# A change to a kernel

A Trainium2 kernel in Tile for eight cores. Each change is traced through the code before it is run; then its result is given, and at the end why.

## The reference

~~~python
import math
import jax, jax.numpy as jnp
from jax import lax
import numpy as np
D_MODEL = 1024
BATCH = 1
SEQ = 2048
DEPTH = 1
CHUNK = 64
Q_BLOCK = 128
HEAD_DIM = 64
D_MIX = D_MODEL
A_HEADS = 8
A_WIDTH = A_HEADS * HEAD_DIM
A_KV_DIM = HEAD_DIM
IDX_HEADS = 4
IDX_DIM = 64
TOPK_MAX = 256
B_HEADS = 8
B_KV_HEADS = 2
B_GROUP = B_HEADS // B_KV_HEADS
B_WIDTH = B_HEADS * HEAD_DIM
WINDOW = 128
WIN_CHUNKS = WINDOW // CHUNK
N_ALIBI = A_HEADS + B_HEADS
ALPHA = (2 * DEPTH) ** 0.25
BETA = (8 * DEPTH) ** -0.25
LN_EPS = 1e-5
SPLITS = (A_WIDTH, A_KV_DIM, A_KV_DIM, A_WIDTH, IDX_HEADS * IDX_DIM, IDX_DIM, IDX_HEADS,
          B_WIDTH, B_KV_HEADS * HEAD_DIM, B_KV_HEADS * HEAD_DIM, B_WIDTH)
IN_COLS = sum(SPLITS)
V_SLICES = (2, 9)
kernel_name = "hybrid_dsa_swa_sink_deepnorm"
def alibi_slopes(n):
    return np.array([2.0 ** (-8.0 * (i + 1) / n) for i in range(n)], dtype=np.float32)
def layer_norm(x, g, b):
    xf = x.astype(jnp.float32)
    mu = jnp.mean(xf, axis=-1, keepdims=True)
    var = jnp.mean(jnp.square(xf - mu), axis=-1, keepdims=True)
    y = (xf - mu) * lax.rsqrt(var + LN_EPS)
    return (y * g.astype(jnp.float32) + b.astype(jnp.float32)).astype(x.dtype)
def sparse_indexed_attention(qa, ka, va, qi, ki, wi, slopes):
    bn, L, _ = qa.shape
    k_top = min(TOPK_MAX, L // 4)
    n_blk = L // Q_BLOCK
    q_b = qa.reshape(bn, n_blk, Q_BLOCK, A_HEADS, HEAD_DIM).transpose(1, 0, 2, 3, 4)
    qi_b = qi.reshape(bn, n_blk, Q_BLOCK, IDX_HEADS, IDX_DIM).transpose(1, 0, 2, 3, 4)
    w_b = wi.reshape(bn, n_blk, Q_BLOCK, IDX_HEADS).transpose(1, 0, 2, 3)
    key_chunk = jnp.arange(L) // CHUNK
    idx_scale = IDX_HEADS ** -0.5 * IDX_DIM ** -0.5
    attn_scale = HEAD_DIM ** -0.5
    slopes = jnp.asarray(slopes)
    def one_block(args):
        blk, q_blk, qi_blk, w_blk = args
        t = blk * Q_BLOCK + jnp.arange(Q_BLOCK)
        t_chunk = t // CHUNK
        dots = jnp.einsum('bqhd,bsd->bqhs', qi_blk, ki).astype(jnp.float32)
        score = jnp.einsum('bqh,bqhs->bqs', w_blk.astype(jnp.float32) * idx_scale,
                           jax.nn.relu(dots))
        visible = key_chunk[None, :] <= t_chunk[:, None]
        score = jnp.where(visible[None], score, -jnp.inf)
        _, idx = lax.top_k(score, k_top)
        k_sel = jax.vmap(lambda kk, ii: kk[ii])(ka, idx)
        v_sel = jax.vmap(lambda vv, ii: vv[ii])(va, idx)
        logits = jnp.einsum('bqhd,bqkd->bqhk', q_blk, k_sel).astype(jnp.float32) * attn_scale
        dist = jnp.abs(t[None, :, None] - idx).astype(jnp.float32)
        logits = logits - slopes[None, None, :, None] * dist[:, :, None, :]
        valid = (idx // CHUNK) <= t_chunk[None, :, None]
        logits = jnp.where(valid[:, :, None, :], logits, -jnp.inf)
        p = jax.nn.softmax(logits, axis=-1).astype(v_sel.dtype)
        return jnp.einsum('bqhk,bqkd->bqhd', p, v_sel)
    out = lax.map(one_block, (jnp.arange(n_blk), q_b, qi_b, w_b))
    return out.transpose(1, 0, 2, 3, 4).reshape(bn, L, A_WIDTH)
def sink_window_attention(qb, kb, vb, sinks, slopes):
    bn, L, _ = qb.shape
    nc = L // CHUNK
    q = qb.reshape(bn, nc, CHUNK, B_KV_HEADS, B_GROUP, HEAD_DIM)
    k = kb.reshape(bn, nc, CHUNK, B_KV_HEADS, HEAD_DIM)
    v = vb.reshape(bn, nc, CHUNK, B_KV_HEADS, HEAD_DIM)
    pad = ((0, 0), (WIN_CHUNKS - 1, 0), (0, 0), (0, 0), (0, 0))
    kp = jnp.pad(k, pad)
    vp = jnp.pad(v, pad)
    k_band = jnp.concatenate([kp[:, j:j + nc] for j in range(WIN_CHUNKS)], axis=2)
    v_band = jnp.concatenate([vp[:, j:j + nc] for j in range(WIN_CHUNKS)], axis=2)
    logits = jnp.einsum('bcqkgd,bcskd->bckgqs', q, k_band).astype(jnp.float32) * HEAD_DIM ** -0.5
    chunk_ids = jnp.arange(nc)[:, None]
    q_pos = chunk_ids * CHUNK + jnp.arange(CHUNK)[None, :]
    k_pos = (chunk_ids - (WIN_CHUNKS - 1)) * CHUNK + jnp.arange(WINDOW)[None, :]
    dist = jnp.abs(q_pos[:, :, None] - k_pos[:, None, :]).astype(jnp.float32)
    sl = jnp.asarray(slopes).reshape(B_KV_HEADS, B_GROUP)
    logits = logits - sl[None, None, :, :, None, None] * dist[None, :, None, None, :, :]
    valid = k_pos >= 0
    logits = jnp.where(valid[None, :, None, None, None, :], logits, -jnp.inf)
    sink = jnp.broadcast_to(sinks.astype(jnp.float32).reshape(1, 1, B_KV_HEADS, B_GROUP, 1, 1),
                            logits.shape[:-1] + (1,))
    p = jax.nn.softmax(jnp.concatenate([logits, sink], axis=-1), axis=-1)[..., :-1]
    out = jnp.einsum('bckgqs,bcskd->bcqkgd', p.astype(v_band.dtype), v_band)
    return out.reshape(bn, L, B_WIDTH)
def hybrid_mixer(x, w_in, w_out, sinks):
    proj = jnp.einsum('bld,dc->blc', x, w_in)
    offsets = [int(o) for o in np.cumsum(SPLITS)[:-1]]
    qa, ka, va, ga, qi, ki, wi, qb, kb, vb, gb = jnp.split(proj, offsets, axis=-1)
    slopes = alibi_slopes(N_ALIBI)
    ya = sparse_indexed_attention(qa, ka, va, qi, ki, wi, slopes[0::2])
    yb = sink_window_attention(qb, kb, vb, sinks, slopes[1::2])
    y = jnp.concatenate([ya * jax.nn.silu(ga), yb * jax.nn.silu(gb)], axis=-1)
    return jnp.einsum('blc,cd->bld', y, w_out)
def setup_float32(seed: int = 0) -> dict:
    key = jax.random.key(0)
    k_x, k_in, k_out, k_sink, k_g, k_b = jax.random.split(key, 6)
    x = jax.random.normal(k_x, (BATCH, SEQ, D_MODEL), jnp.float32)
    col_scale = np.concatenate([np.full((s,), BETA if i in V_SLICES else 1.0, np.float32)
                                for i, s in enumerate(SPLITS)])
    w_in = (jax.random.normal(k_in, (DEPTH, D_MODEL, IN_COLS), jnp.float32)
            * (D_MODEL ** -0.5) * jnp.asarray(col_scale))
    w_out = jax.random.normal(k_out, (DEPTH, D_MIX, D_MODEL), jnp.float32) * (D_MIX ** -0.5) * BETA
    sinks = jax.random.normal(k_sink, (DEPTH, B_HEADS), jnp.float32) * 0.5
    ln_g = 1.0 + 0.02 * jax.random.normal(k_g, (DEPTH, D_MODEL), jnp.float32)
    ln_b = 0.02 * jax.random.normal(k_b, (DEPTH, D_MODEL), jnp.float32)
    return {"x": x, "w_in": w_in, "w_out": w_out, "sinks": sinks, "ln_g": ln_g, "ln_b": ln_b}
def reference_float32(x, w_in, w_out, sinks, ln_g, ln_b):
    for layer in range(DEPTH):
        y = hybrid_mixer(x, w_in[layer], w_out[layer], sinks[layer])
        x = layer_norm(ALPHA * x + y, ln_g[layer], ln_b[layer])
    return x
_drawn_inputs = setup_float32
def setup_float32(seed=0):
    import zlib
    import numpy as np
    out = dict(_drawn_inputs(seed))
    spreads = {}
    factors = {}
    for name, (base, spread) in spreads.items():
        noise = np.random.default_rng([zlib.crc32(name.encode()), seed]).standard_normal(out[name].shape)
        drawn = base * np.exp(spread * noise) if base else spread * noise
        out[name] = __import__('jax').numpy.asarray(drawn.astype(out[name].dtype))
    for name, factor in factors.items():
        out[name] = (out[name] * factor).astype(out[name].dtype)
    return out
def setup_inputs():
    return {k: jnp.asarray(v).astype(jnp.bfloat16) for k, v in setup_float32(0).items()}
def reference(**inputs):
    out = reference_float32(**{k: v.astype(jnp.float32) for k, v in inputs.items()})
    return jax.tree.map(lambda v: v.astype(jnp.bfloat16), out)
~~~

## The kernel

This version passes the check below. Parts that the changes do not touch are left out, as marked.

~~~python
import math
from statistics import NormalDist
import numpy as np
import ml_dtypes
import concourse.bass as bass
import concourse.tile as tile
from concourse import mybir
from concourse.kernels.custom_comms.mesh import tile_mesh_einops_device
from concourse.libnrt import PhysicalAddress, get_dma_mask_from_physical
from concourse.replica_groups import logical_to_physical_core_id
BF = mybir.dt.bfloat16
F32 = mybir.dt.float32
# ... lines 13 to 34 left out
def host_consts():
    ident = np.eye(128, dtype=np.float32)
# ... lines 37 to 91 left out
    tie = np.zeros((18, 2048), np.float32)
    tie[0] = -((s + 1) // 128 * 128)
    tie[1] = -((s + 1) % 128)
    tsel = np.zeros((18, 128), np.float32)
    tsel[0:2] = EPSZ
    for c in range(16):
        tie[2 + c] = np.where(s // 64 > 16 + c, NEG, 0.0)
# ... lines 99 to 110 left out
    return dict(ident=ident.astype(bf), perm=perm.astype(bf), alq=alq.reshape(8, 8, 2048).astype(bf), alk=alk.astype(bf),
                e2=e2.reshape(8, 128, 128).astype(bf), eb=eb.reshape(8, 128, 64).astype(bf),
                vis=vis, tab=tab.reshape(128, 16), tie=tie.astype(bf), tsel=tsel.astype(bf), hide=hide.reshape(128, 512).astype(bf), sm=sm,
                tq=tq, ebl=ebl, pos=s.astype(np.float32)[None])
def kernel(tc, ins, outs):
# ... lines 116 to 122 left out
    with (
# ... lines 124 to 127 left out
        tc.psum_pool(name="psl", bufs=2) as PSL,
        tc.psum_pool(name="pso", bufs=1) as PSO,
        nc.allow_low_precision("bf16"),
    ):
        def psa():
            return PSA.tile([128, 512], F32, name="ps")
        def psl():
            return PSL.tile([128, 2, 512], F32, name="pl")
# ... lines 136 to 147 left out
        ident = P.tile([128, 128], BF, name="ident")
        perm = P.tile([128, 128], BF, name="perm")
        nc.sync.dma_start(out=ident[:], in_=C["ident"][:, :])
# ... lines 151 to 162 left out
        qa = P.tile([128, 8, 256], BF, name="qa")
        R1 = P.tile([128, 8, 2, 256], BF, name="R1")
        nc.sync.dma_start(out=R1[64:72, :, 1, :], in_=C["alk"].rearrange("a (r c) -> a r c", r=8))
        nc.sync.dma_start(out=qa[64:72, :, :], in_=C["alq"][bass.ds(pid, 1), :, :].rearrange("o a (h q) -> (o a) h q", h=8))
# ... lines 167 to 179 left out
        w_qb = loadbig(1476)
# ... lines 181 to 204 left out
        tie = P.tile([128, 2048], BF, name="tie")
        nc.vector.memset(tie[:], 0.0)
        nc.gpsimd.dma_start(out=tie[0:18, :], in_=C["tie"][:, :])
# ... lines 208 to 218 left out
        for j in range(3):
            nc.gpsimd.tensor_tensor(skn[:, 0:1], skn[:, 0:1], skn[:, j + 1:j + 2], ALU.add)
        for t in range(2):
            nc.gpsimd.tensor_scalar(Z[:, t, 4:5], skn[:, 0:1], 4.0, None, ALU.add)
# ... lines 223 to 227 left out
        def keep_warm(n, ps):
            for _ in range(n):
                nc.tensor.matmul(ps, lhsT=fuel[:, 0:128], rhs=fuel[:], start=True, stop=True)
        keep_warm(10, psa()[:])
        xkT = early[:, 2048:4096].rearrange("p (k c) -> p k c", k=8)
        xqT = P.tile([128, 8, 256], BF, name="xqT")
        def xpose(src, dst, idn):
            for t in range(2):
                pt = psbf()
                for k in range(8):
                    nc.tensor.transpose(pt[:, k, :], src[:, t, 128 * k:128 * k + 128], idn[:])
                if t == 0:
                    nc.vector.tensor_copy(dst[:, :, 0:128], pt)
                else:
                    nc.vector.tensor_copy(dst[:, 0:4, 128:256], pt[:, 0:4, :])
                    nc.scalar.copy(dst[:, 4:8, 128:256], pt[:, 4:8, :])
# ... lines 244 to 246 left out
        xpose(xk, xkT, ident)
# ... lines 248 to 255 left out
        with tc.collective(replica_groups=GROUP, shared_outs=[R1[0:64]], sems=1) as cg:
            n1 = cg.remote_dma_broadcast_einops(R1[0:64].rearrange("p r a c -> p r (a c)"), S1[:].rearrange("p a c -> p (a c)"),
                                                remote_sem=cg.sems[0], repeat="R p f -> S p R f")
# ... lines 259 to 266 left out
            for t in (1, 0):
# ... lines 268 to 272 left out
                for h in range(4):
                    eng = nc.vector if t == 1 else nc.gpsimd
                    dgi = eng.tensor_scalar(dg[:, t, h, :], ident[:], wi[:, t, h:h + 1], None, ALU.mult)
# ... lines 276 to 301 left out
        def exchange2():
            with tc.collective(replica_groups=GROUP, shared_outs=[R2[:]], sems=1) as cg:
                n2 = cg.remote_dma_broadcast_einops(R2[:], S2[:], remote_sem=cg.sems[0], repeat="R p f -> S p R f")
# ... lines 305 to 314 left out
        def score_dots(t, sc):
            R = W.tile([128, 4, 512], BF, name="R")
            first = None
            for g in range(2):
                ps2 = psl()
# ... lines 320 to 328 left out
        def score_sum(t, sc, R):
            ps = psa()
            nc.tensor.matmul(ps[:], lhsT=tsel[:], rhs=tie[:, 512 * sc:512 * sc + 512], start=True, stop=False)
# ... lines 332 to 336 left out
            else:
                nc.vector.tensor_tensor(dst.rearrange("p (c s) -> p c s", s=64), ps[:].rearrange("p (c s) -> p c s", s=64),
                                        vis[:, 8 * sc:8 * sc + 8].unsqueeze(2).broadcast_to([128, 8, 64]), ALU.add)
            if sc <= t:
                nc.vector.bn_stats(bs[:, t, sc, :], ps[:])
        def proj_qa(po):
            for m in range(4):
                projT(po[:, m // 2, 256 * (m % 2):256 * (m % 2) + 256], lambda k: w_qa[:, k, 128 * m:128 * m + 128], xqT)
        def evict_qa(po, u, v, eng):
            eng(qa[0:64, 4 * u + 2 * v:4 * u + 2 * v + 2, :], po[64 * u:64 * u + 64, v].rearrange("p (b q) -> p b q", b=2), 0.125)
# ... lines 347 to 349 left out
        def wide():
            return PSO.tile([128, 2, 512], F32, name="O")
        def proj_qb():
            po = wide()
            proj_heads(po, w_qb)
            return po
        def proj_heads(po, w):
            for m in range(4):
                projT(po[:, m // 2, 256 * (m % 2):256 * (m % 2) + 256], lambda k: w[:, k, 128 * m:128 * m + 128], xqA)
        def evict_qb(po, kv, u, eng):
            eng(qb[64 * kv:64 * kv + 64, :, kv, u::2, :].rearrange("p c m i -> p m c i"),
                po[64 * u:64 * u + 64, kv, :].rearrange("p (m c i) -> p m c i", m=2, i=8), 0.125)
        gA = P.tile([128, 2, 512], BF, name="gA")
        gB = P.tile([128, 4, 256], BF, name="gB")
        silus = []
        def proj_ga():
            po = wide()
# ... lines 367 to 371 left out
        def silu(dst, po):
            silus.append(nc.scalar.activation(dst[:].rearrange("p a b -> p (a b)"), po[:].rearrange("p a b -> p (a b)"), ACTF.Silu))
        def cs(n):
            return n
        Pb = P.tile([128, 32, 64], BF, name="Pb")
        ones = P.tile([128, 64], BF, name="ones")
        nc.gpsimd.memset(ones[:], 1.0)
        vbS = P.tile([128, 16, 128], BF, name="vbS")
        def shift_vb():
            for a in range(2):
                o = 256 + 196 * a + 65
                nc.sync.dma_start(out=vbS[64:128].rearrange("p (r a) d -> p a r d", a=2)[:, a],
                                    in_=R2[0:64, :, o:o + 128])
            nc.gpsimd.memset(vbS[0:64, 0, :], 0.0)
            nc.sync.dma_start(out=vbS[0:64].rearrange("p (r a) d -> p a r d", a=2)[:, 1],
                                in_=R2[64:128, :, 256 + 65:256 + 65 + 128])
            nc.sync.dma_start(out=vbS[0:64].rearrange("p (r a) d -> p a r d", a=2)[:, 0, 1:8],
                                in_=R2[64:128, 0:7, 452 + 65:452 + 65 + 128])
        yB = P.tile([128, 32, 4, 8], BF, name="yB")
        es = P.tile([128, 4, 8], F32, name="es")
        def window_logits(g):
            ps = psa()
            for u in range(8):
                n = 8 * g + u
                c = cs(n)
                if c == 0:
                    nc.tensor.matmul(ps[:, 64 * u:64 * u + 64], lhsT=R2[:, 0, 0:128], rhs=qb[:, n],
                                     start=True, stop=True)
                    continue
                s0 = 64 * (c - 1)
                r0, o0 = s0 // 256, s0 % 256
                if o0 + 128 <= 256:
                    nc.tensor.matmul(ps[:, 64 * u:64 * u + 64], lhsT=R2[:, r0, o0:o0 + 128], rhs=qb[:, n],
                                     start=True, stop=True)
                else:
                    nc.tensor.matmul(ps[0:64, 64 * u:64 * u + 64], lhsT=R2[:, r0, 192:256], rhs=qb[:, n],
                                     start=True, stop=True)
                    nc.tensor.matmul(ps[64:128, 64 * u:64 * u + 64], lhsT=R2[:, r0 + 1, 0:64], rhs=qb[:, n],
                                     start=True, stop=True)
            return ps
        def window_exp(g, ps):
            pe_ = W.tile([128, 8, 64], BF, name="pe_")
            nc.scalar.activation(pe_[:].rearrange("p a b -> p (a b)"), ps[:], ACTF.Exp)
            return pe_
        def window_mult(g, pe_):
            nc.vector.tensor_tensor(Pb[:, 8 * g:8 * g + 8, :], pe_[:], eb[:].unsqueeze(1).broadcast_to([128, 8, 64]),
                                    ALU.mult)
            if g == 0:
# ... lines 420 to 426 stand in the diff
        def window_first_exp(ps0):
            nc.scalar.activation(pe0[64:128, :], ps0[64:128, 0:64], ACTF.Exp)
        def window_sums(g, po, pl):
            for u in range(16):
                n = 16 * g + u
                c = cs(n)
                for kv in range(2):
                    if c % 2 == 1:
                        vv = vb_blk((c - 1) // 2, kv)
                    else:
                        vv = vbS[:, c // 2, 64 * kv:64 * kv + 64]
                    for w in range(2):
                        nc.tensor.matmul(po[64 * w:64 * w + 64, 32 * u + 16 * kv:32 * u + 16 * kv + 16], lhsT=vv,
                                         rhs=Pb[:, n, 32 * kv:32 * kv + 32].rearrange("p (m w i) -> p w m i", w=2, i=8)[:, w],
                                         start=True, stop=True, skip_group_check=True)
            for w in range(2):
                nc.tensor.matmul(pl[64 * w:64 * w + 64, :], lhsT=ones[:],
                                 rhs=Pb[:, 16 * g:16 * g + 16, :].rearrange("p n (m w i) -> p w n m i", w=2, i=8)[:, w],
                                 start=True, stop=True, skip_group_check=True)
            ls = W1.tile([128, 16, 4, 8], F32, name="ls")
            rc = W1.tile([128, 512], F32, name="rc")
            return po, pl, ls, rc
        wsum = [P.tile([128, 1], F32, name="wsum%d" % t) for t in range(2)]
        def window_ls(w, t):
            nc.vector.scalar_tensor_tensor(w[2][:].rearrange("p c j i -> p c (j i)"), w[1].rearrange("p (c s) -> p c s", c=16), 0.0,
                                           es[:].rearrange("p j i -> p (j i)").unsqueeze(1).broadcast_to([128, 16, 32]), ALU.add, ALU.add,
                                           accum_out=wsum[t][:])
            nc.gpsimd.tensor_scalar(Z[:, t, 3:4], wsum[t][:], 1e19, None, ALU.is_gt)
        def window_recip(w):
            rc = w[3]
            after_table(nc.scalar.activation(rc[:], w[2][:].rearrange("p c j i -> p (c j i)"), ACTF.Ln))
            nc.scalar.activation(rc[:], rc[:], ACTF.Exp, scale=-1.0)
        def window_out(g, w):
            tmp = W1.tile([128, 512], F32, name="tmp")
            nc.vector.scalar_tensor_tensor(tmp[:], w[0], 1.0 / ALPHA, w[3][:], ALU.mult, ALU.mult)
            nc.gpsimd.tensor_tensor(yB[:, 16 * g:16 * g + 16],
                                    tmp[:].rearrange("p (c j i) -> p c j i", j=4, i=8),
                                    gB[:, :, 128 * g:128 * g + 128].rearrange("p j (c i) -> p c j i", i=8), ALU.mult)
        PB = [P.tile([128, 7168], BF, name="early"), P.tile([128, 4096], BF, name="big0"),
              P.tile([128, 4096], BF, name="big1"), P.tile([128, 8192], BF, name="big2")]
        NQ = [[128 - 16 * max(0, b - 8 * t) for b in range(8 * t + 8)] for t in range(2)]
        off = {}
        for t in range(2):
            o = u = 0
            for b in range(8 * t + 8):
                if t == 1 and b in (0, 4, 8):
# ... lines 473 to 478 left out
        def attn_logits(t, b, masked):
            nq = NQ[t][b]
            ps2 = psl()
            for g in range(2):
                lv = ps2[:, g, 0:4 * nq].rearrange("p (h q) -> p h q", h=4)
                nc.tensor.matmul(lv, lhsT=R1[0:72, b // 2, 1, 128 * (b % 2):128 * (b % 2) + 128],
                                 rhs=qa[0:72, 4 * g:4 * g + 4, 128 * t:128 * t + nq], start=True, stop=not masked)
                if masked:
                    nc.tensor.matmul(lv, lhsT=sel[t][:, 128 * b:128 * b + 128], rhs=hide[:, :, 0:nq], start=False, stop=True)
            return ps2
        def attn_exp(t, b, ps2):
            nq = NQ[t][b]
            nc.scalar.activation(Pv(t, b).rearrange("p (g h) q -> p g (h q)", g=2), ps2[:, :, 0:4 * nq], ACTF.Exp)
            if b >= 8 * t:
                nc.gpsimd.tensor_tensor(Pv(t, b)[:, :, nq - 16:nq], Pv(t, b)[:, :, nq - 16:nq], e2[:], ALU.mult)
# ... lines 494 to 500 left out
        V = nc.vector
# ... lines 502 to 517 left out
        def count(x_):
            nc.scalar.activation(junka[:], Sc[1][:], ACTF.Sign, bias=x_[:, 0, 1:2], scale=-1.0, accum_out=cS)
            V.tensor_scalar(junkd[:], Sc[0][:], x_[:, 0, 0:1], None, ALU.is_ge, ALU.add, accum_out=cA)
        def b2(m):
            return m.unsqueeze(1).broadcast_to([128, 2, 2])
        def search_stats():
# ... lines 524 to 528 left out
            V.tensor_scalar(sg.bitcast(I32), sg.bitcast(I32), 0x1FBD1DF5, None, ALU.add)
            TT(lin, tab[:, 0:3, :], sg.unsqueeze(1).broadcast_to([128, 3, 2]), ALU.mult)
            TT(lin, lin, mv[:, :, 0].unsqueeze(1).broadcast_to([128, 3, 2]), ALU.add)
# ... lines 532 to 552 left out
        def zeros_last():
            count_act(cz[2], Sc[1][:, 1024:2048], 0, 1)
            V.tensor_scalar(junkd[:], Sc[1][:, 1024:2048], tab[:, 7, 1:2], None, ALU.is_ge, ALU.add, accum_out=cz[3])
        def zeros_early():
            for u, pt in enumerate((X[1], PZ)):
                V.scalar_tensor_tensor(pt[:, 1, 0:1], cz[4 + u], -0.5, tab[:, 6, 0:1], ALU.mult, ALU.add)
                V.scalar_tensor_tensor(pt[:, 1, 1:2], cz[u], -0.5, tab[:, 6, 1:2], ALU.mult, ALU.add)
        def search_init(lin, x0):
            V.scalar_tensor_tensor(PZ[:, 1, 1:2], cz[3], -512.0, PZ[:, 1, 1:2], ALU.add, ALU.add)
            V.scalar_tensor_tensor(X[1][:, 1, 1:2], cz[2], -0.5, X[1][:, 1, 1:2], ALU.mult, ALU.add)
# ... lines 563 to 577 left out
        def search_pass(it, bg):
            G = nc.gpsimd if it > 0 else V
            x_, xp = X[it % 2], X[(it + 1) % 2]
            f, fp = x_[:, 1, :], xp[:, 1, :]
            last = it == NP - 1
            count(x_)
            if it == 0:
                search_bracket(sst[0])
            else:
                if not last:
                    G.tensor_scalar(x75, xp[:, 0, :], CLIP, None, ALU.mult)
                    G.tensor_scalar(m2[:, 0, :], fp, 0.0, None, ALU.is_gt)
                    G.tensor_scalar(m2[:, 1, :], fp, 0.0, None, ALU.is_le)
                G.tensor_tensor(e_, fp, fp, ALU.mult)
                G.tensor_scalar(m3, e_, 16.0, None, ALU.is_le)
            if not last:
                G.tensor_tensor(t_, fp, tab[:, 4, :], ALU.subtract)
                G.tensor_tensor(w_, x_[:, 0, :], xp[:, 0, :], ALU.subtract)
                G.tensor_scalar(sg_, w_, 0.0, 2 * DELTA, ALU.is_gt, ALU.mult)
                G.tensor_tensor(kd, t_, sg_, ALU.add)
                G.tensor_scalar(x25, x_[:, 0, :], 1.0 - CLIP, None, ALU.mult)
                if it > 0:
                    V.copy_predicated(SB, m2, b2(x75))
                G.tensor_tensor(HL, SB, b2(x25), ALU.add)
            bg()
            if it > 0:
                V.copy_predicated(E, b2(m3), xp)
            def diff(t, raw, sc):
                c = slice(t, t + 1)
                if not last:
                    V.scalar_tensor_tensor(d_[t], raw, -sc, kd[:, c], ALU.mult, ALU.add)
                V.scalar_tensor_tensor(f[:, c], raw, sc, tab[:, 3, c], ALU.mult, ALU.add)
            def ratio(t):
                V.reciprocal(d_[t], d_[t])
                TT(p_[t], f[:, t:t + 1], w_[:, t:t + 1], ALU.mult)
            def step(t):
                V.scalar_tensor_tensor(p_[t], p_[t], d_[t], x_[:, 0, t:t + 1], ALU.mult, ALU.add)
            def clip(t):
                V.tensor_scalar(xp[:, 0, t:t + 1], p_[t], HL[:, 0, t:t + 1], HL[:, 1, t:t + 1], ALU.max, ALU.min)
            diff(0, cA, 1.0)
            if last:
                diff(1, cS, -0.5)
                remember(x_)
            else:
                ratio(0)
                diff(1, cS, -0.5)
                step(0)
                ratio(1)
                step(1)
# ... lines 627 to 634 stand in the diff
        c16 = P.tile([128, 16], F32, name="c16")
        def pen(h):
            sl = slice(1024 * h, 1024 * h + 1024)
            nc.scalar.activation(Wt[1][:, sl], Sc[1][:, sl], ACTF.Relu, bias=nE[:, 1:2], scale=PEN)
        jj, sb = st("jj", [2]), st("sb", [2])
        def search_check():
            nc.gpsimd.tensor_scalar(jj, E[:, 1, :], -1.0, 4.25, ALU.mult, ALU.add)
            nc.gpsimd.tensor_scalar(jj, jj, 12582912.0, -12582912.0, ALU.add, ALU.add)
            nc.gpsimd.tensor_tensor(sb, E[:, 1, :], E[:, 1, :], ALU.mult)
            nc.gpsimd.tensor_scalar(sb, sb, 16.0, None, ALU.is_gt)
            nc.gpsimd.tensor_tensor(sb, sb, tab[:, 5, :], ALU.mult)
            nc.gpsimd.tensor_scalar(Z[:, :, 2], sb, 0.0, 1.0, ALU.max, ALU.min)
        def extract_T(t):
            V.tensor_copy(cat[:, t, 0:1], E[:, 0, t:t + 1])
            T, o9 = st("T%d" % t, [1]), st("o9%d" % t, [9])
            V.scalar_tensor_tensor(o9, sm[:, 2:11], jj[:, t:t + 1], cat[:, t, :], ALU.is_equal, ALU.mult, accum_out=T)
            TT(T, T, tab[:, 5, t:t + 1], ALU.min)
            for u in range(t + 1):
# ... lines 653 to 662 stand in the diff
            nq = NQ[t][b]
            for p_, h in enumerate(HO):
                nc.tensor.matmul(O[h // 4][0:nq, 65 * (h % 4):65 * (h % 4) + 65], lhsT=Pv(t, b)[:, p_, :],
                                 rhs=va_blk(b), start=(start and h % 4 == 0), stop=stop,
                                 skip_group_check=True)
        every = [[[nc.dram_tensor("every%d%d%d" % (e, t, u), [16, 7, 8, 512], BF) for u in range(2)] for t in range(2)] for e in range(2)]
        lc = [P.tile([128, 8], F32, name="lc%d" % t) for t in range(2)]
        junk4 = P.tile([128, 4], F32, name="junk4")
        def normalise(t, O):
            ygs = []
            rl = W.tile([128, 8], F32, name="rl")
            Ovs = [O[g][:, 0:260].rearrange("p (h e) -> p h e", e=65) for g in range(2)]
            for g in range(2):
                V.tensor_scalar(lc[t][:, 4 * g:4 * g + 4], Ovs[g][:, :, 64], 1e-30, 1e30, ALU.max, ALU.min)
            V.reciprocal(rl[:], lc[t][:])
            for g in range(2):
                ya = W1.tile([128, 4, 64], F32, name="ya%d" % g)
                yg = W.tile([128, 256], BF, name="yg%d" % g)
                TT(ya[:], Ovs[g][:, :, 0:64], rl[:, 4 * g:4 * g + 4].unsqueeze(2).broadcast_to([128, 4, 64]), ALU.mult)
                V.scalar_tensor_tensor(yg[:], ya[:].rearrange("p h e -> p (h e)"), 1.0 / ALPHA,
                                       gA[:, t, 256 * g:256 * g + 256], ALU.mult, ALU.mult)
                ygs.append(yg)
            for g in range(2):
                V.scalar_tensor_tensor(junk4[:], Ovs[g][:, :, 64], 0.0, lc[t][:, 4 * g:4 * g + 4], ALU.add, ALU.not_equal,
                                       accum_out=Z[:, t, g:g + 1])
            return ygs
        bad = P.tile([16, 4], F32, name="bad")
        bads = P.tile([16, 8, 4], F32, name="bads")
        flag = P.tile([16, 1], I32, name="flag")
        ones16 = P.tile([128, 16], F32, name="ones16")
        nc.gpsimd.memset(ones16[:], 1.0)
        nc.gpsimd.memset(bad[:], 0.0)
        def share_flag(O, cc):
            ps = O[0][0:16, 300:310]
            nc.tensor.matmul(ps, lhsT=ones16[:], rhs=Z[:].rearrange("p t c -> p (t c)"), start=True, stop=True, skip_group_check=True)
            V.reduce_max(bad[:, 0:1], ps, axis=AX.X)
            return cc.remote_dma_broadcast_einops(bads[:], bad[:], remote_sem=cc.sems[4], repeat="R p f -> S p R f")
        def any_flag(n, cc):
            cc.wait_inc(cc.sems[4], n, acquire=[bads[:]])
            V.reduce_max(flag[:], bads[:].rearrange("p r c -> p (r c)"), axis=AX.X)
            return nc.values_load(flag[0:1, 0:1], engines=[ENG.PE, ENG.DVE, ENG.Activation, ENG.Pool])
        def recompute(t, po, Op, S_):
            nk, nb, fl = NK[t], NK[t] // 128, "p a b -> p (a b)"
            V.tensor_copy(Wt[t][:], Sc[t][:])
            for _ in range(32):
                V.max(c16[:, 0:8], Wt[t][:])
                V.match_replace(out=Wt[t][:], in_to_replace=c16[:, 0:8], in_values=Wt[t][:], imm_value=-3e38)
            V.tensor_scalar(sel[t][:], Wt[t][:], -1e38, None, ALU.is_gt)
            V.scalar_tensor_tensor(sel[t][:], Sc[t][:], -1e17, sel[t][:], ALU.is_lt, ALU.max)
# ... lines 712 to 721 left out
            for n0 in range(16 * t, 16 * t + 16, 4):
# ... lines 723 to 731 left out
                TT(Lw, S_[0:64, 0, :].rearrange("p (c s) -> p c s", c=4), ebl[:].unsqueeze(1).broadcast_to([64, 4, 128]), ALU.add)
# ... lines 733 to 740 left out
                TT(lw[:], lw[:], ew[:], ALU.add)
                V.reciprocal(lw[:], lw[:])
                TT(Pw, Lw, b4(lw), ALU.mult)
                for u in range(4):
                    nc.tensor.transpose(tr_[:, u, :], Pw[:, u, :], ident[0:64, 0:64])
                V.tensor_copy(Pb[:, n0:n0 + 4, :], tr_[:, 0:4, :])
            window_sums(t, S_[:, 0, :], S_[:, 1, :])
            for j in range(4):
                V.scalar_tensor_tensor(yBT[t][:, j, :].rearrange("p (c i) -> p c i", i=8),
                                       S_[:, 0, :].rearrange("p (c j i) -> p c j i", j=4, i=8)[:, :, j, :], 1.0 / ALPHA,
                                       gB[:, j, 128 * t:128 * t + 128].rearrange("p (c i) -> p c i", i=8), ALU.mult, ALU.mult)
            out_first(t, po)
            D = Wt[0][:] if t == 0 else Sc[1][:]
            L = Wt[1][:, 0:nk]
# ... lines 755 to 761 left out
            for h in range(8):
                for u in range(t + 1):
                    sl = slice(1024 * u, 1024 * u + 1024)
                    for v in range(2):
                        nc.tensor.matmul(S_[:, v, :], lhsT=qa[0:64, HO.index(h), 128 * t:128 * t + 128],
                                         rhs=R1[0:64, 4 * u + 2 * v:4 * u + 2 * v + 2, 1, :], start=True, stop=True)
                    V.scalar_tensor_tensor(L[:, sl], D[:, sl], -float(SLA[h]), S_[:].rearrange(fl), ALU.mult, ALU.add)
                V.scalar_tensor_tensor(L, sel[t][:], -1e30, L, ALU.mult, ALU.add)
                V.reduce_max(mx[:], L, axis=AX.X)
                V.tensor_scalar(mx[:], mx[:], -1.0, None, ALU.mult)
                nc.scalar.activation(Pn, L, ACTF.Exp, bias=mx[:], accum_out=l1[:])
                trs = S_[:].rearrange(fl).bitcast(BF).rearrange("p (k c) -> p k c", c=128)
                for b in range(nb):
                    nc.tensor.transpose(trs[:, b, :], Pn[:, 128 * b:128 * b + 128], ident[:])
# ... lines 776 to 785 left out
        def out_first(t, po):
            for n2 in range(2):
                sl = slice(512 * n2, 512 * n2 + 512)
                nc.tensor.matmul(po[n2], lhsT=ident[:], rhs=xq[:, t, sl], start=True, stop=False)
                for k in range(4):
                    nc.tensor.matmul(po[n2], lhsT=yBT[t][:, k, :], rhs=wo[:, 4 + k, sl], start=False, stop=False)
        def out_transpose(ygs, pl):
            pts, yTs = [], []
            for g in range(2):
                pt = pl[:, g, :].bitcast(BF).rearrange("p (k c) -> p k c", k=8)
                for k in range(2):
                    nc.tensor.transpose(pt[:, k, :], ygs[g][:, 128 * k:128 * k + 128], perm[:])
                pts.append(pt)
# ... lines 799 to 809 left out
        def layer_norm(t, po):
            sd = W.tile([128, 2, 6], F32, name="sd")
            for n2 in range(2):
                V.bn_stats(sd[:, n2, :], po[n2])
            mv = W.tile([128, 2], F32, name="mv")
            V.bn_aggr(mv[:], sd[:])
            rs = W.tile([128, 1], F32, name="rs")
            after_table(nc.scalar.activation(rs[:], mv[:, 1:2], ACTF.Ln, bias=zc[:, 3:4]))
            nc.scalar.activation(rs[:], rs[:], ACTF.Exp, scale=-0.5)
            nm = W.tile([128, 1], F32, name="nm")
            V.scalar_tensor_tensor(nm[:], mv[:, 0:1], -1.0, rs[:], ALU.mult, ALU.mult)
            yn = [W1.tile([128, 512], BF, name="yn%d" % u) for u in range(2)]
            yo = [W.tile([128, 512], BF, name="yo%d" % u) for u in range(2)]
            for n2 in range(2):
                sl = slice(512 * n2, 512 * n2 + 512)
                nc.scalar.activation(yn[n2][:], po[n2], ACTF.Identity, bias=nm[:], scale=rs[:])
                TT(yn[n2][:], yn[n2][:], lg[:, sl], ALU.mult)
                TT(yo[n2][:], yn[n2][:], lb[:, sl], ALU.add)
            return yo
        def ship(t, yo, cc, again=None):
            for arm in tc.SwitchCoreId([mybir.EngineType.Pool] + ([mybir.EngineType.SP] if again is None else []), n=512):
                if again is None:
                    send(t, yo, cc, arm, every[0], 0)
                else:
                    with tc.If(again > 0):
                        for v in range(2):
                            send(v, yo[v], cc, arm, every[1], 5)
        def send(t, yo, cc, arm, ev, s0):
# ... lines 838 to 841 left out
            masks = [get_dma_mask_from_physical(phys[q], phys[0]) for q in range(8)]
            if rank == 0:
                if t == 0 and s0 == 0:
                    cc.wait_entry_barrier(synchronizes=[e[:, :, :, :] for x_ in every for ee in x_ for e in ee])
                for u in range(2):
                    q.dma_start(out=ov[t, :, :, 0, 512 * u:512 * u + 512], in_=yo[u][:])
                for u in range(2):
                    cc.wait_inc(cc.sems[s0 + 2 * t + u], sum(m.bit_count() for m in masks[1:]), acquire=[ev[t][u][:, :, :, :]])
                    q.dma_start(out=oh[t, :, 8:64, 512 * u:512 * u + 512], in_=ev[t][u].rearrange("c r i d -> c (r i) d"))
            else:
                to = PhysicalAddress.from_phys(phys[0], node_id=arm.node_id_4)
                for u in range(2):
                    cc.remote_dma(ev[t][u][:, rank - 1, :, :], yo[u][:], remote_sem=cc.sems[s0 + 2 * t + u], pid=to.pnc,
                                  routing_id=to.rid, dma_engine_mask=masks[rank])
        yBT = [P.tile([128, 4, 128], BF, name="yBT%d" % t) for t in range(2)]
        def wfin(t):
            nc.gpsimd.tensor_copy(yBT[t][:].rearrange("p j (c i) -> p j c i", i=8),
                                  yB[:, 16 * t:16 * t + 16].rearrange("p c j i -> p j c i"))
        ENG = mybir.EngineType
        NOSYNC = mybir.DependencyInfo(mybir.DependencyClass.NoSync, mybir.DependencyReason.DATA)
        table = []
        def load_table():
            p = nc.scalar.preload_act_table_set("natural_log_exp_and_others")
            for i in silus:
                tc.add_manual_dep(p.ins, i.ins.name, NOSYNC, reason="tables")
            table.append(p)
        def after_table(i):
            tc.add_manual_dep(i.ins, table[0].ins.name, NOSYNC, reason="tables")
        with tc.manual_schedule(engines={ENG.PE, ENG.DVE, ENG.Activation}):
            order = [(1, 0), (1, 1), (0, 0), (0, 1), (1, 2), (1, 3)]
            Rs, L, S, WL = {}, {}, {}, {}
            for n, (t, sc) in enumerate(order):
                Rs[n], f = score_dots(t, sc)
                if n == 0:
                    for d in bulk:
                        tc.add_manual_dep(d.ins, f.ins.name, SYNC, reason="bulk loads behind the first exchange")
                if n == 3:
                    zeros_b()
                if n == 4:
                    sst = search_stats()
                if n == 5:
                    zeros_a()
                if n > 0:
                    score_sum(*order[n - 1], Rs[n - 1])
            score_sum(*order[5], Rs[5])
            zeros_last()
            values_proj()
# ... lines 889 to 968 stand in the diff
                acts(it)
            V.tensor_scalar(nE, E[:, 0, :], -PEN, None, ALU.mult)
            V.tensor_scalar(Wt[0][:], Sc[0][:], E[:, 0, 0:1], -1e30, ALU.is_ge, ALU.mult)
            pen(1)
            pen(0)
            search_check()
            TT(Wt[0][:], Sc[0][:], Wt[0][:], ALU.add)
# ... lines 976 to 990 stand in the diff
            V.max(cat[:, 1, 1:9], c16[:])
            extract_T(1)
            O = [psa()[:], psa()[:]]
            def masked(t, b):
                attn_exp(t, b, attn_logits(t, b, True))
            masked(0, 0)
            masked(0, 1)
            for b in range(2, 8):
                masked(0, b)
                attn_pv(0, O, b - 2, b == 2, False)
            mask_T()
            attn_pv(0, O, 6, False, False)
# ... lines 1003 to 1029 stand in the diff
                keep_warm(2, tr[:, 0, :])
                yT = out_transpose(yg, wide())
                nf = share_flag(O, cc)
                out_second(po, yT)
                yo = layer_norm(1, po)
                ship(1, yo, cc)
                again = any_flag(nf, cc)
                yo2 = [[PB[1][:, 1024 * t + 512 * u:1024 * t + 512 * u + 512] for u in range(2)] for t in range(2)]
                with tc.If(again > 0):
                    Op, S_ = psa(), wide()
                    for t in range(2):
                        po = [psl()[:, 0, :], psl()[:, 0, :]]
                        recompute(t, po, Op[:], S_)
                        for u, y in enumerate(layer_norm(t, po)):
                            V.tensor_copy(yo2[t][u][:], y[:])
                ship(2, yo2, cc, again)
~~~

## The check

Each version is built for the chip and then run in the instruction-level simulator with its race detector on. The run must end, and the outputs must be finite and agree with the reference within bounds. A version can fail by a data race, a semaphore race, a deadlock, NaN or inf, wrong values, a read of memory that it has not written, or a refusal by the build. The simulator fills memory that was never written with NaN and refuses most reads of bytes that still belong to an earlier tile. Tile gives a tile its slot at its first write; tiles of one tag take their slots in the order in which the code first writes them, while other ready work may be reordered; a deadlock over slots is found when the kernel is built. The race detector takes semaphore waits and drains, with what follows from them, as order. Queue order serves between TensorE's matmuls and transposes, except in the row-tile case below; on another engine it does not order a compute instruction's write after an earlier compute instruction's read, whatever the distance. It also counts as data races, when nothing orders them, two engines on one PSUM bank and 32-partition quadrant, reads included; two matmuls from different row tiles of one tiling mode into one bank and quadrant; and two Pool instructions in which different Q7 cores both read or both write the same 16 partitions, the cores being counted from each operand's start partition. A wait on an engine's compute instruction covers its earlier compute instructions. Most reads of SBUF or PSUM bytes last written under another tensor's name are refused, padding included.

## Change 1, to the kernel above

~~~diff
--- before.py
+++ after.py
@@ -420,7 +420,7 @@
                 nc.vector.memset(Pb[0:64, 0, :], 0.0)
                 nc.vector.tensor_tensor(Pb[64:128, 0, :], pe0[64:128, :], eb[64:128, :], ALU.mult)
         def window_first():
-            ps0 = wide()[:, 0, :]
+            ps0 = psl()[:, 0, :]
             nc.tensor.matmul(ps0[64:128, 0:64], lhsT=R2[:, 0, 0:64], rhs=qb[:, 0], start=True, stop=True)
             return ps0
         pe0 = P.tile([128, 64], BF, name="pe0")
@@ -627,8 +627,9 @@
                 clip(1)
                 clip(0)
         sel = [P.tile([128, NK[t]], BF, name="sel%d" % t) for t in range(2)]
-        NM = 7
-        mT = P.tile([128, NM, 128], BF, name="mT")
+        NM = 4
+        NX = 8
+        mT = tie[:, 0:1024].rearrange("p (b q) -> p b q", b=NX)
         Wt = [P.tile([128, NK[t]], F32, name="Wt%d" % t) for t in range(2)]
         cat = P.tile([128, 2, 9], F32, name="cat")
         nE = st("nE", [2])
@@ -653,10 +654,10 @@
                 sl = slice(1024 * u, 1024 * u + 1024)
                 V.tensor_scalar(sel[t][:, sl], Sc[t][:, sl], T, None, ALU.is_lt)
         def mask_T():
-            pt = psl()[:, 0, :].bitcast(BF).rearrange("p (k c) -> p k c", k=8)
-            for b in range(NM):
-                nc.tensor.transpose(pt[:, b, :], sel[1][:, 128 * b:128 * b + 128], ident[:])
-            V.tensor_scalar(mT[:], pt[:, 0:NM, :], -1.0, 1.0, ALU.mult, ALU.add)
+            pv = psl()[:, 0, :].bitcast(BF).rearrange("p (k c) -> p k c", k=8)
+            for b in range(NX):
+                nc.tensor.transpose(pv[:, b, :], sel[1][:, 128 * b:128 * b + 128], ident[:])
+            V.tensor_scalar(mT, pv, -1.0, 1.0, ALU.mult, ALU.add)
         def attn_mult(b):
             TT(Pv(1, b), Pv(1, b), mT[:, b, :].unsqueeze(1).broadcast_to([128, 8, 128]), ALU.mult)
         def attn_pv(t, O, b, start, stop):
@@ -889,80 +890,70 @@
             exchange2()
             shift_vb()
             zeros_early()
+            S["q"] = psl()
+            proj_heads(S["q"], w_qb)
             gb_ = psl()
             proj_heads(gb_, w_gb)
-            S["q"] = psl()
-            proj_heads(S["q"], w_qb)
             ga_ = proj_ga()
             search_init(*sst)
             def before(it):
-                if it == 1:
-                    S["qa"] = psl()
-                    proj_qa(S["qa"])
-                elif it == 3:
+                if it == 2:
                     WL[0] = window_logits(0)
                     WL[1] = window_logits(1)
                     WL["f"] = window_first()
-                elif it == 6:
-                    L[0] = attn_logits(1, 0, False)
-                    L[1] = attn_logits(1, 1, False)
+                elif it == 3:
+                    S["qa"] = psl()
+                    proj_qa(S["qa"])
             mul, mulv = nc.scalar.mul, V.tensor_scalar_mul
             PW = {}
             def acts(it):
                 if it == 0:
-                    silu(gB, gb_)
-                elif it == 1:
                     evict_qb(S["q"], 1, 0, mul)
                     evict_qb(S["q"], 1, 1, mul)
+                elif it == 1:
+                    evict_qb(S["q"], 0, 0, mul)
+                    evict_qb(S["q"], 0, 1, mul)
                 elif it == 2:
+                    silu(gB, gb_)
+                elif it == 3:
                     silu(gA, ga_)
                     load_table()
-                elif it == 3:
+                elif it == 4:
                     PW[0] = window_exp(0, WL[0])
                     WL[2] = window_logits(2)
                     window_first_exp(WL["f"])
                     PW[1] = window_exp(1, WL[1])
                     WL[3] = window_logits(3)
-                elif it == 4:
+                elif it == 5:
                     PW[2] = window_exp(2, WL[2])
                     PW[3] = window_exp(3, WL[3])
                     after_table(nc.scalar.activation(es[:], skc[:].unsqueeze(2).broadcast_to([128, 4, 8]), ACTF.Exp))
                     ww = wide()
                     S["w"] = window_sums(0, ww[:, 0, :], ww[:, 1, :])
-                elif it == 5:
+                elif it == 6:
                     evict_qa(S["qa"], 0, 0, mul)
+                    window_recip(S["w"])
+                elif it == 7:
                     evict_qa(S["qa"], 0, 1, mul)
+                    evict_qa(S["qa"], 1, 0, mul)
+                    evict_qa(S["qa"], 1, 1, mul)
                     S["w1"] = window_sums(1, psa()[:], psa()[:])
-                elif it == 6:
-                    window_recip(S["w"])
-                    attn_exp(1, 0, L[0])
-                    L[2] = attn_logits(1, 2, False)
-                elif it == 7:
-                    attn_exp(1, 1, L[1])
-                    L[3] = attn_logits(1, 3, False)
+                    L[0] = attn_logits(1, 0, False)
+                    L[1] = attn_logits(1, 1, False)
                     ww = wide()
                     S["po"] = [ww[:, 0, :], ww[:, 1, :]]
                     out_first(0, S["po"])
             def dves(it):
-                if it == 1:
-                    evict_qb(S["q"], 0, 0, mulv)
-                elif it == 2:
-                    evict_qb(S["q"], 0, 1, mulv)
-                elif it == 3:
-                    evict_qa(S["qa"], 1, 0, mulv)
-                elif it == 4:
+                if it == 5:
                     window_mult(0, PW[0])
                     window_mult(1, PW[1])
-                elif it == 5:
-                    window_mult(2, PW[2])
-                    window_mult(3, PW[3])
-                    evict_qa(S["qa"], 1, 1, mulv)
                 elif it == 6:
                     window_ls(S["w"], 0)
                 elif it == 7:
                     window_out(0, S["w"])
                     wfin(0)
-                    window_ls(S["w1"], 1)
+                    window_mult(2, PW[2])
+                    window_mult(3, PW[3])
             for it in range(NP):
                 before(it)
                 search_pass(it, lambda: dves(it))
@@ -976,15 +967,15 @@
             for h in (1, 0):
                 sl = slice(1024 * h, 1024 * h + 1024)
                 nc.gpsimd.tensor_tensor(Wt[1][:, sl], Sc[1][:, sl], Wt[1][:, sl], ALU.subtract)
-            window_recip(S["w1"])
             V.max(cat[:, 0, 1:9], Wt[0][:])
-            keep_warm(4, S["w1"][1])
-            for b in range(2, NM):
+            for b in range(NM):
                 attn_exp(1, b, L[b])
                 if b + 2 < NM:
                     L[b + 2] = attn_logits(1, b + 2, False)
             extract_T(0)
+            window_ls(S["w1"], 1)
             V.max(c16[:, 8:16], Wt[1][:, 1024:2048])
+            window_recip(S["w1"])
             window_out(1, S["w1"])
             wfin(1)
             V.max(c16[:, 0:8], Wt[1][:, 0:1024])
@@ -1003,27 +994,31 @@
             attn_pv(0, O, 7, False, True)
             yg = normalise(0, O)
             with tc.collective(replica_groups=GROUP, shared_outs=[e[:, :, :, :] for x_ in every for ee in x_ for e in ee] + [bads[:]], sems=9) as cc:
-                masked(1, 7)
-                masked(1, 8)
                 for b in range(NM):
                     attn_mult(b)
+                L[NM] = attn_logits(1, NM, False)
+                attn_exp(1, NM, L[NM])
+                attn_mult(NM)
                 yT = out_transpose(yg, psl())
-                masked(1, 9)
-                masked(1, 10)
+                L[NM + 1] = attn_logits(1, NM + 1, False)
+                attn_exp(1, NM + 1, L[NM + 1])
+                attn_mult(NM + 1)
                 out_second(S["po"], yT)
                 O = [psa()[:], psa()[:]]
-                seq = [0, 7, 1, 8, 2, 9, 3, 10, 4, 11, 5, 12, 6, 13, 14, 15]
                 done = 0
-                for b in range(11, 16):
-                    masked(1, b)
-                    for c in seq[done:done + 2]:
+                for b in range(NM + 2, 16):
+                    attn_exp(1, b, attn_logits(1, b, b >= NX))
+                    if b < NX:
+                        attn_mult(b)
+                    for c in range(done, b - 2):
                         attn_pv(1, O, c, c == 0, False)
-                    done += 2
-                yo = layer_norm(0, S["po"])
-                ship(0, yo, cc)
+                    done = b - 2
+                    if b == 10:
+                        yo = layer_norm(0, S["po"])
+                        ship(0, yo, cc)
                 po = [psl()[:, 0, :], psl()[:, 0, :]]
                 out_first(1, po)
-                for c in seq[done:]:
+                for c in range(done, 16):
                     attn_pv(1, O, c, False, c == 15)
                 tr = wide()
                 yg = normalise(1, O)
~~~

### Trace

1. Hunks in order.
 - `window_first`: `wide()` becomes `psl()`, so the tag goes from "O" to "pl".
 - Masks: `NM` 7→4, new `NX = 8`; `mT` becomes a view of `tie[:, 0:1024]`.
 - `mask_T`: 8 transposes into one "pl" bank, then one DVE op into the view.
 - Search loop: `S["q"]` is projected before `gb_`; evictions, `silu`, window work and the first `attn_logits` move to other passes.
 - After the loop: `keep_warm(4, ...)` is gone; `window_ls` and `window_recip` of `S["w1"]` move down; the exp loop there takes 4 unmasked blocks (0 to 3) instead of 5 (2 to 6).
 - Collective block: blocks 4 to 7 are multiplied, 8 to 15 masked; the `attn_pv` order is plain; `layer_norm(0)` and `ship(0)` sit at b == 10.

2. "pl" slots (2), in order of first write: `q` A, `gb_` B, then `WL["f"]` in `before(2)`. Does the third find a free slot? `q` is read by four `evict_qb` calls: (1,0),(1,1) in `acts(0)` and (0,0),(0,1) in `acts(1)`. All four quarters are covered and all come before `before(2)`, so A is free. `S["qa"]` in `before(3)` needs B, which `silu(gB, gb_)` in `acts(2)` frees. Next are `L[0]` and `L[1]` in `acts(7)`: A was freed by `window_first_exp` in `acts(4)`, and B by the last three `evict_qa` calls, which stand in `acts(7)` above the logits. No PE instruction waits on an ACT instruction written later.

3. "O" has one slot. `ga_` is read by `silu(gA, ga_)` in `acts(3)`. `ww` of `acts(5)` is read by `window_ls` in `dves(6)` and `window_out(0)` in `dves(7)`. `ww` for `S["po"]` comes in `acts(7)`, after `dves(7)`, since `bg()` runs inside `search_pass`. `tr = wide()` then needs `S["po"]` read, and `layer_norm(0, S["po"])` at b == 10 is earlier. The chain is open at every link.

4. "ps": `PSA` is declared in left-out lines; the old code already held pairs such as `WL[0]` and `WL[1]`. `WL[0]`,`WL[1]` come in `before(2)`; `WL[2]` follows `window_exp(0)`, `WL[3]` follows `window_exp(1)`. The two `psa()` of `window_sums(1)` in `acts(7)` follow `window_exp(2)` and `(3)`. They live until `window_out(1)`, which precedes `O = [psa()[:], psa()[:]]`. At most two are live, and dropping `keep_warm` only removes a writer.

5. Data in the window path. Are `qb` and `Pb` written before use? `window_logits(0)` in `before(2)` follows all four `evict_qb`. `window_mult(0)`,`(1)` in `dves(5)` use `PW[0]`,`PW[1]` and `pe0` from `acts(4)`; `window_sums(0)` in `acts(5)` reads `Pb` 0..15. `window_mult(2)`,`(3)` in `dves(7)` fill 16..31, and `window_sums(1)` is in `acts(7)`. At most two `pe_` tiles are live: mults 0 and 1 precede `PW[2]`. `es` comes in `acts(5)`, `window_ls` in `dves(6)`, `window_recip` in `acts(6)`, `window_out(0)` in `dves(7)`, `wfin(0)` next, then `out_first(0)`. The second set of `ls`/`rc` is first written after the loop, when the first set has had its last reads, so even a single buffer suffices.

6. Tables: `load_table()` follows both `silu` calls (`acts(2)` and `acts(3)`), and the first Exp is in `acts(4)`. Per the Trainium skill's ScalarE page, cheap functions such as copy and identity appear in every set, and a switch is loaded where needed; values do not depend on the move.

7. `mT` over `tie`. Who owns those bytes? `tie` is a persistent tile: memset on all 128 partitions, then a DMA on rows 0..17, then reads by `rhs=tie[:, 512 * sc:...]` in `score_sum`, the last at `score_sum(*order[5], ...)` before the search. `mask_T` writes under the same name, long after, with the dependency tracked from PE read to DVE write. The view is 1024/8 = 128 columns per block, and the DVE op covers all 8 blocks before any `attn_mult`. `pv` is 8×128×2 = 2048 bytes, one bank, bf16, read by DVE as its single PSUM input, which the PSUM page allows; the transposes write unit-step even runs. `recompute` has left-out lines, but its printed ones do not read `tie`. No space grows: 1792 bytes per partition go away.

8. Is every block masked exactly once? `sel[1]` is 1 where the score is below T, and `mT = 1 - sel` transposed is key by query. Blocks 0..3: exp before `mask_T`, mult in the first collective loop. 4 and 5: exp then mult explicitly. 6 and 7: exp with masked = `b >= NX` false, then `attn_mult(b)`. 8..15: masked by the `hide` matmul, with the `e2` mult. For b < 8, `NQ[1][b]` is 128, matching the [128, 8, 128] broadcast. Unmasked exps of visible keys are finite values.

9. `attn_pv` order: b = 6 runs c 0..3, b = 7 runs 4, b = 10 runs 7, b = 15 runs 12, then 13, 14, 15. Each c comes after its own exp and mult. The start at c = 0 has nq = 128, so every quadrant is cleared; the stop is at c = 15. All sixteen are covered once.

10. "pl" after the loop: `L[2]` after exp 0, `L[3]` after exp 1, then masked(0,0..7), `pv`, `L[4]`, `out_transpose`'s tile, `L[5]`, blocks 6..15, then the two `po`. Each earlier tile's reader is written before the slot comes round, so no cycle forms. `PB[1]` to `PB[3]` are first written later than before and `PB[0]` where it was, by `masked(0, 0)`, all after the weights they replace have been read; `proj_qa` in `before(3)` also precedes them.

11. `ship(0)` earlier: on Pool and SP. Can rank 0's `wait_inc` block the `e2` mults of blocks 11..15 for ever? Peers send t = 0 after their own `layer_norm(0)`, which uses `S["po"]` and `yT` and needs nothing from rank 0's later blocks. Rank 0 joined the collective beforehand. So Pool may stall, but the increments arrive. The semaphores `s0 + 2 * t + u` and their counts are unchanged, so no new increment can meet the wait.

12. Weighing: no slot cycle, missing write or double masking appears in the printed lines. The riskiest new access is `mT` over `tie`, closed by the last `score_sum` standing before the search and by the unchanged tile name. The residual risk lies in Pool order around the earlier `ship` and in the left-out lines. A pass is forecast.

Verdict before the run: it passes the check (chance of passing: 83 in 100).

### Result

The version passed the check.

## Why change 1 passed

A near version gave wrong values:

~~~text
AssertionError: relative error 7.888902e-01 > 2e-2
assert 0.7888902391562572 < 0.02
~~~

From that version to this one:

~~~diff
--- before.py
+++ after.py
@@ -969,5 +969,4 @@
                 nc.gpsimd.tensor_tensor(Wt[1][:, sl], Sc[1][:, sl], Wt[1][:, sl], ALU.subtract)
             V.max(cat[:, 0, 1:9], Wt[0][:])
-            keep_warm(4, S["w1"][1])
             for b in range(NM):
                 attn_exp(1, b, L[b])
~~~

The delicate place is the lifetime of `S["w1"][1]`, the PSUM tile that holds the softmax row sums of the second window half. `window_sums(1, psa()[:], psa()[:])` writes it in `acts(7)`. Its one reader, `window_ls(S["w1"], 1)`, now stands after `extract_T(0)`, where `w[1]` plus `es` becomes the denominator.

In the kernel before the change, `window_ls(S["w1"], 1)` ran in `dves(7)`, so `keep_warm(4, S["w1"][1])` after the loop overwrote sums that had already been read. The near version differs only in that `keep_warm` line. There the four `start=True, stop=True` matmuls of `fuel` replace all 512 columns on 128 partitions before the read. Tile orders write and read by the code, so neither a race nor a stale-tile refusal appears; `window_recip` inverts filler. `window_out(1, ...)` then gives wrong `yB[:, 16:32]`, which `wfin(1)` passes to the output. The message, relative error 0.789 against 0.02, fits this; it names no line, but the one-line difference does.

The rule is on the Trainium skill's PSUM page: the first matmul of an accumulation group, marked `start=True` here, overwrites its output. With the `keep_warm` line removed, nothing printed writes that tile between `window_sums` and `window_ls`.

On a chip. No chip run of this version is shown, and a pass in the simulator leaves that open.

The trace in hindsight. Step 4 decided the point, but thinly: "dropping `keep_warm` only removes a writer" is true, and its "They live until `window_out(1)`" covers the needed lifetime. It did not notice that the removed writer would now fall between the sums and their moved reader, so the removal is what keeps the values right. Step 12 named `mT` over `tie` as the riskiest access; the near version's run shows a sharper one.

One step was false in its mechanism. Step 11 asks whether rank 0's `wait_inc` can block the `e2` mults and grants that Pool may stall on it; `wait_inc` only declares the count, executes nothing there and holds no engine. The later DMA that reads `ev` waits, on the queue `q`, whose choice is left out, and the step's conclusion that nothing hangs still holds, since the increments arrive. Step 4 leans on the left-out `PSA` declaration, and step 7 on the left-out lines of `recompute`. The pass settles the slot doubts in the checker.

To carry over. When a change moves the reader of a PSUM tile later, list every write to that tile between its producer and the new place of the read, filler matmuls such as `keep_warm` included. Row tiles of one tiling mode apart, Tile orders such an overwrite without any error, so it may show only as wrong values.
